# A change to a kernel

A Trainium2 kernel in raw Bass. Each change is traced through the code before it is run; then its result is given, and at the end why.

## The inputs

From the reference program:

~~~python
D_MODEL = 2048
BATCH = 1
SEQ = 512
DEPTH = 1
SB_HEADS = 8
SB_HEAD_DIM = 128
SB_WIDTH = SB_HEADS * SB_HEAD_DIM
SB_BLOCK = 128
HG_HEADS = 8
HG_KEY_DIM = 128
HG_VAL_DIM = 128
HG_K_WIDTH = HG_HEADS * HG_KEY_DIM
HG_V_WIDTH = HG_HEADS * HG_VAL_DIM
HG_CHUNK = 64
IN_COLS = 3 * SB_WIDTH + 2 * HG_K_WIDTH + 2 * HG_V_WIDTH + 2 * D_MODEL
D_FF = 5632
CONV_WIDTH = 3
EPS = 1e-6
kernel_name = "hybrid_stickbreaking_hgrn2_convffn"
_drawn_inputs = setup_inputs
def setup_inputs(seed: int = 0) -> dict:
    key = jax.random.key(seed)
    ks = jax.random.split(key, 16)
    f32 = jnp.float32
    nrm = lambda k, shape, s: jax.random.normal(k, shape, f32) * s
    return {
        "x": nrm(ks[0], (BATCH, SEQ, D_MODEL), 1.0),
        "g_mix": 1.0 + nrm(ks[1], (DEPTH, D_MODEL), 0.02),
        "w_in": nrm(ks[2], (DEPTH, D_MODEL, IN_COLS), D_MODEL ** -0.5),
        "g_q": 1.0 + nrm(ks[3], (DEPTH, SB_HEAD_DIM), 0.02),
        "g_k": 1.0 + nrm(ks[4], (DEPTH, SB_HEAD_DIM), 0.02),
        "lb_logits": nrm(ks[5], (DEPTH + 1, HG_K_WIDTH), 0.5),
        "g_hg_out": 1.0 + nrm(ks[6], (DEPTH, HG_VAL_DIM), 0.02),
        "p_a": nrm(ks[7], (DEPTH, SB_WIDTH, D_MODEL), SB_WIDTH ** -0.5),
        "p_b": nrm(ks[8], (DEPTH, HG_V_WIDTH, D_MODEL), HG_V_WIDTH ** -0.5),
        "w_o": nrm(ks[9], (DEPTH, D_MODEL, D_MODEL), D_MODEL ** -0.5),
        "g_ffn": 1.0 + nrm(ks[10], (DEPTH, D_MODEL), 0.02),
        "w_up": nrm(ks[11], (DEPTH, D_MODEL, 2 * D_FF), D_MODEL ** -0.5),
        "conv_w": nrm(ks[12], (DEPTH, CONV_WIDTH, 2 * D_FF), CONV_WIDTH ** -0.5),
        "conv_b": nrm(ks[13], (DEPTH, 2 * D_FF), 0.02),
        "w_down": nrm(ks[14], (DEPTH, D_FF, D_MODEL), D_FF ** -0.5),
    }
def setup_inputs(seed=0):
    import zlib
    import numpy as np
    out = dict(_drawn_inputs(seed))
    spreads = {}
    factors = {'g_mix': 4.102,
     'g_q': 28.393,
     'g_k': 26.674,
     'lb_logits': 2.908,
     'g_hg_out': 8.0,
     'g_ffn': 13.263,
     'conv_b': 13.085}
    for name, (base, spread) in spreads.items():
        noise = np.random.default_rng([zlib.crc32(name.encode()), seed]).standard_normal(out[name].shape)
        drawn = base * np.exp(spread * noise) if base else spread * noise
        out[name] = __import__('jax').numpy.asarray(drawn.astype(out[name].dtype))
    for name, factor in factors.items():
        out[name] = (out[name] * factor).astype(out[name].dtype)
    return out
~~~

## The kernel

This version passes the check below. Parts that the changes do not touch are left out, as marked.

~~~python
import numpy as np
import concourse.bass as bass
from concourse import mybir
F32 = mybir.dt.float32
F32R = mybir.dt.float32r
I32 = mybir.dt.int32
ALU = mybir.AluOpType
ACT = mybir.ActivationFunctionType
P = 128
SEQ = 512
DM = 2048
KT = DM // P
HEADS = 8
# ... lines 14 to 18 left out
UK = 8
UC = UK * P
WSLOTS = 4
# ... lines 22 to 26 left out
HEAD_UNITS = 14
HEAD_TILES = 7
HEADS_PER_BODY = 2
BODY1 = HEADS_PER_BODY * HEAD_UNITS
UNITS1 = HEADS * HEAD_UNITS
UNITS2 = 2 * KT
# ... lines 33 to 39 stand in the diff
START_P = START_G + 2 * GATE_TILES
START2 = START_P + PAIR_SLOTS
RAWS, PLACES = 3, 3
FOURTH = 11
START3 = START2 + UNITS2
START4 = START3 + UNITS3
HALF = SEQ // 2
KP = KT // 2
CYCLE = KP + GROUP
RING = 6
SC = 4 * P
WC = 7 * P
# ... lines 52 to 54 left out
XS = [(0, 1), (1, 2), (2, 3), (3, 4)] + [(k, k + 2) for k in range(4, KT, 2)]
WARM, HALVED = 14, 3
ROUNDED = 2
def feed_forward_slots():
# ... lines 59 to 74 left out
                ("down", [(c + 1, d - 1, GROUPS_F[10], False, True)])]
    slots += pair(8)
    slots += [("down", [whole(c, 11), whole(c + 1, 11)]) for c in range(0, 8, 2)]
# ... lines 78 to 84 stand in the diff
assert [t[1] for t in TABLE[:NPRE]] == [f for f in range(3) for _ in range(KP)] and NPRE % RING == 0
assert SLOTS == 528
DOWNS = sorted((d, c) for t in TABLE if t[0] == "down" for c, d, _, _, last in t[1] if last)
# ... lines 88 to 97 left out
WIDE_PAIRS = GATE_PAIRS
# ... lines 99 to 101 left out
TILES_G = HEADS * HEAD_TILES
# ... lines 103 to 105 left out
P_MIX, P_FFN, P_CONV = 0, KT, 2 * KT
P_LB0 = P_CONV + 2 * FT * 4
P_LB1 = P_LB0 + HEADS
P_GQ = P_LB1 + HEADS
P_GK, P_GH = P_GQ + 1, P_GQ + 2
# ... lines 111 to 117 stand in the diff
    return sum(raw_place(i) == raw_place(j) for i in range(j + 1))
class Steps:
    def __init__(self, eng, sem):
# ... lines 121 to 124 left out
    def wait(self, back=0):
        self.eng.wait_ge(self.sem, self.base + (self.n - back))
def build_program(nc, x_t, wstream, wgates, wslots, wfirst, params, out_t):
    gates_dram = nc.dram_tensor("gates_scratch", (KT, 2, P, SEQ), F32, kind="Internal").ap()
    sums_dram = nc.dram_tensor("sums_scratch", (NGATE + NPRE, P, WC), F32, kind="Internal").ap()
    base = (nc.sbuf_base + 63) // 64 * 64
    T = SEQ * 4
# ... lines 132 to 136 left out
    g_raw = [sb(f"g_raw{j}", WC, 4 * WC * j) for j in range(RAWS)]
# ... lines 138 to 142 left out
    R3 = R2 + KT * T
    R4 = R3 + KT * T
    u_both = sb("u_both", 2 * KT * SEQ, R1, F32R)
    u_hi, u_lo = u_both[:, 0:KT * SEQ], u_both[:, KT * SEQ:2 * KT * SEQ]
# ... lines 147 to 156 left out
    SP = NZ + 3 * P
# ... lines 158 to 169 left out
    kn_hi, kn_lo = (sb(n, 2 * P, 32 * 1024 + 2 * T + j * 8 * P, F32R) for j, n in enumerate(("kn_hi", "kn_lo")))
    assert 2 * T + 16 * P <= 8 * NP
    S = sb("S", NB * SEQ, at)
    cq = sb("cq", 6 * P, at + NB * T)
    kc = sb("kc", SEQ, at + NB * T + 4 * 6 * P)
    pre = sb("pre", SEQ, at + NB * T + 4 * 6 * P + T)
    suf = sb("suf", SEQ, at + NB * T + 4 * 6 * P + 2 * T)
    assert at + NB * T + 4 * 6 * P + 3 * T <= R4
    tile = [R4 + j * T for j in range(12)]
# ... lines 179 to 181 left out
    TOP = ROW[2]
    S_hi, S_lo = sb("S_hi", TOP, 40 * 1024, F32R), sb("S_lo", TOP, 40 * 1024 + 4 * TOP, F32R)
    v_hi2, v_lo2 = sb("v_hi2", 2 * P, 40 * 1024 + 8 * TOP, F32R), sb("v_lo2", 2 * P, tile[3], F32R)
# ... lines 185 to 191 stand in the diff
    g_parts = sb("g_parts", 2 * KT * SEQ, R1)
    g_out = [sb(f"g_out{j}", SEQ, tile[10 + j]) for j in range(2)]
    g_in = [sb(f"g_in{j}", 2 * SEQ, tile[2 * j]) for j in range(2)]
    xr = [sb(f"xr{j}", SEQ, tile[j]) for j in range(2)]
    hb = [sb(f"hb{j}", SEQ, tile[10 + j]) for j in range(2)]
    c0 = R4 + 12 * T
# ... lines 198 to 241 left out
    par = sb("par", NPAR, c0)
    c0 = (c0 + 4 * NPAR + 31) // 32 * 32
    lb = sb("lb", 4 * HEADS, c0)
    c0 += 16 * HEADS
# ... lines 246 to 250 left out
    ntri, nones, nmask = (sb(n, P, tile[j]) for j, n in enumerate(("ntri", "nones", "nmask")))
    banks = nc.alloc_psum_tensor("bank", [P, 8 * SEQ], F32)
# ... lines 253 to 259 stand in the diff
    w_hi_ready, w_ready = sem("w_hi_ready"), sem("w_ready")
    unit_done = sem("unit_done")
    tile_out = sem("tile_out")
    par_mix_in, par_in = sem("par_mix_in"), sem("par_in")
    x_arrived = [sem(f"x_arrived{j}") for j in range(len(XS))]
# ... lines 265 to 271 left out
    sq_hi_ready, sq_ready, ssq_done, ms_ready, rs_ready = (
        sem("sq_hi_ready"), sem("sq_ready"), sem("ssq_done"), sem("ms_ready"), sem("rs_ready"))
# ... lines 274 to 278 left out
    mix_done, sig_ready, silu_done = sem("mix_done"), sem("sig_ready"), sem("silu_done")
    S_hi_ready, S_lo_ready, v_lo_ready = sem("S_hi_ready"), sem("S_lo_ready"), sem("v_lo_ready")
    xl_ready, lev_done, sel_ready, cross_ready = (
        sem("xl_ready"), sem("lev_done"), sem("sel_ready"), sem("cross_ready"))
    yb_ready, diagonal_taken = sem("yb_ready"), sem("diagonal_taken")
    prod_ready, prod_hi_ready, prod_lo_ready = sem("prod_ready"), sem("prod_hi_ready"), sem("prod_lo_ready")
    u_raw_ready, t_hi_ready, t_kp_ready = sem("u_raw_ready"), sem("t_hi_ready"), sem("t_kp_ready")
    gw_step, gw_sums, gate_step = sem("gw_step"), sem("gw_sums"), sem("gate_step")
# ... lines 287 to 299 left out
    p1_ready, up_out, first_out, a_ready, dve4_step = (
        sem("p1_ready"), sem("up_out"), sem("first_out"), sem("a_ready"), sem("dve4_step"))
# ... lines 302 to 313 left out
    def col(t, j):
        return t[:, bass.ds(j, 1)] if not isinstance(j, int) else t[:, j:j + 1]
# ... lines 316 to 342 left out
    def own_blocks(t):
        a = t[:, 4 * P:4 * P + 1]
        first = bass.AP(tensor=a.tensor, offset=a.offset, ap=[list(a.ap[0]), [3 * P, 2], [1, 2 * P]])
# ... lines 346 to 361 left out
        _, at_, width = KINDS[t - 1]
# ... lines 363 to 378 left out
    def gate_unit(k):
        return WSLOTS + START_P + KP * (k + 1)
# ... lines 381 to 394 left out
    with nc.Block() as block:
        @block.sync
        def _(sp_):
            def load_unit(n, slot):
                sp_.dma_start(w_raw[slot][:, :], wstream[n, :, :]
                              if isinstance(n, int) else wstream[bass.ds(n, 1), :, :]
                              .rearrange("o p c -> (o p) c")).then_inc(w_in_slot[slot], 16)
# ... lines 402 to 405 left out
            HC = UC // 2
            def load_half(n, half):
                here = slice(half * HC, (half + 1) * HC)
                sp_.dma_start(w_raw[n][:, here], wstream[n, :, here]).then_inc((half_in, w_in_slot)[half][n], 16)
            sp_.dma_start(par[:, 0:KT], params[:, 0:KT]).then_inc(par_mix_in, 16)
            load_half(0, 0)
            for e, (k0, k1) in enumerate(XS):
                sp_.dma_start(x_in[:, k0 * SEQ:k1 * SEQ], x_t[:, k0 * SEQ:k1 * SEQ]).then_inc(x_arrived[e], 16)
# ... lines 414 to 423 left out
            sp_.dma_start(par[:, KT:NPAR], params[:, KT:NPAR]).then_inc(par_in, 16)
            load_unit(3, 3)
            with sp_.Fori(1, START_P // WSLOTS) as r:
                for slot in range(WSLOTS):
                    sp_.wait_ge(unit_done, r * WSLOTS + (slot + 1))
                    load_unit(r * WSLOTS + slot, slot)
            for lane in range(LANES):
                sp_.wait_ge(sums_step[3][lane], 16 * (NGATE // LANES))
            for j in range(PAIR_SLOTS):
                raw = raw_place(j)
                if j == FOURTH:
                    sp_.wait_ge(t_kp_ready, KP)
                elif j < RAWS:
                    sp_.wait_ge(unit_done, WSLOTS + START_P - (3, 3, 2)[j])
# ... lines 438 to 453 stand in the diff
                    sp_.wait_ge(unit_done, r * WSLOTS + (slot + 1))
                    load_unit(r * WSLOTS + (slot - PAIR_SLOTS), slot)
            for lane in range(LANES):
                sp_.wait_ge(sums_step[3][lane], 16 * ((NGATE + NPRE) // LANES))
            for n in range(NPRE):
                if n < RING:
                    sp_.wait_ge(unit_done, WSLOTS + START4 - WSLOTS + min(n, WSLOTS - 1) + 1)
                else:
                    sp_.wait_ge(slot_done, n - RING + 1)
                sp_.dma_start(w4_raw[n % RING][:, :], sums_dram[NGATE + n, :, :]).then_inc(w4_in[n % RING], 16)
            with sp_.Fori(NPRE // RING, SLOTS // RING) as r:
                for ring in range(RING):
                    sp_.wait_ge(slot_done, r * RING + (ring + 1 - RING))
# ... lines 467 to 469 left out
            for e in range(d + 1 - STAGES, d + 1):
                _, done, value = stage_of(e)
                sp_.wait_ge(done, value)
            sp_.wait_ge(slot_done, SLOTS - RING)
            sp_.dma_start(part_sum[:, :], out_t[:, c * SEQ:]).then_inc(part_sum_in, 16)
            sp_.wait_ge(last_ready, 1)
            sp_.dma_start(out_t[:, c * SEQ:(c + 1) * SEQ], last_out[:, 0:SEQ]).then_inc(last_stored, 16)
            for half in range(2):
                at_ = SEQ + HALF * half
                sp_.wait_ge(last_ready, 2 + half)
                sp_.dma_start(out_t[:, c * SEQ + at_:c * SEQ + at_ + HALF],
                              last_out[:, at_:at_ + HALF]).then_inc(last_stored, 16)
            sp_.wait_ge(last_stored, 16 * 3)
        @block.gpsimd
        def _(pool):
# ... lines 485 to 511 left out
            def first_sums(stage_, batch):
                if stage_ > 0:
                    for lane in range(LANES):
                        pool.wait_ge(sums_step[stage_ - 1][lane], 16 * (BATCH // LANES) * (batch + 1))
                for n in range(batch * BATCH, (batch + 1) * BATCH):
# ... lines 517 to 519 left out
                    def at_(j, k=1):
                        return sums_dram[n, :, j * P:(j + k) * P]
                    if stage_ == 0:
                        pool.dma_start(sums_dram[n, :, :], wfirst[n, :, :]).then_inc(done, 16)
                    if stage_ == 1:
                        pool.dma_start(at_(S1, 2), at_(A22, 2), accum_op=ALU.add).then_inc(done, 16)
                    if stage_ == 2:
                        pool.dma_start(at_(S2), at_(S1), accum_op=ALU.add).then_inc(done, 16)
                    if stage_ == 3:
# ... lines 529 to 536 stand in the diff
            def load_gates(c, j):
                src = gates_dram[c, :, :, :] if isinstance(c, int) else \
                    gates_dram[bass.ds(c, 1), :, :, :].rearrange("o a p c -> (o a) p c")
                pool.dma_start(g_in[j][:, :].rearrange("p (a c) -> p a c", a=2),
                               src.rearrange("a p c -> p a c")).then_inc(gate_in[j], 16)
            for g in range(GATES):
                if g == GATES - 2:
                    for j in range(2):
                        pool.wait_ge(gate_stored[j], 16 * 2)
                    pool.wait_ge(unit_done, gate_unit(GATE_PAIRS - 1) - 1)
# ... lines 547 to 556 left out
            for j in range(2):
                pool.wait_ge(m_raw_ready, KT)
                pool.dma_start(xr[j][:, :], x_t[:, j * SEQ:(j + 1) * SEQ]).then_inc(xr_in[j], 16)
            with pool.Fori(0, KT // 2 - 1) as r:
                for j in range(2):
                    pool.wait_ge(tile_out, r * 2 + (2 + TILES3 + j + 1))
                    pool.dma_start(cols(out_t, r * 2 + j), hb[j][:, :]).then_inc(h_stored[j], 16)
                    pool.dma_start(xr[j][:, :], cols(x_t, r * 2 + (j + 2))).then_inc(xr_in[j], 16)
# ... lines 565 to 585 left out
        def _(act):
            steps = Steps(act, act_step)
            def split_hi(n, slot, arrived):
                act.wait_ge(w_in_slot[slot], arrived)
                act.wait_ge(unit_done, n + 1)
                act.activation(w_hi[slot][:, :], w_raw[slot][:, :], ACT.Copy).then_inc(w_hi_ready, 1)
# ... lines 592 to 604 left out
            HC = UC // 2
            def first_hi(n, half):
                here = slice(half * HC, (half + 1) * HC)
                act.wait_ge((half_in, w_in_slot)[half][n], 16)
                act.activation(w_hi[n][:, here], w_raw[n][:, here],
                               ACT.Copy).then_inc((half_hi, w_hi_ready)[half], 1)
# ... lines 611 to 615 left out
            for k in range(KT):
                for e, (k0, _) in enumerate(XS):
                    if k == k0:
                        act.wait_ge(x_arrived[e], 16)
                act.activation(cols(u_hi, k), cols(x_in, k), ACT.Copy,
                               scale=col(par, P_MIX + k)).then_inc(u_hi_ready, 1)
# ... lines 622 to 639 left out
            act.activation(lb[:, 0:2 * HEADS], lb[:, 2 * HEADS:4 * HEADS], ACT.Exp).then_inc(lb_exp, 1)
# ... lines 641 to 643 left out
            def inv_sqrt_start(ready, value, done):
# ... lines 645 to 647 left out
                act.activation(rs[:, :], rs[:, :], ACT.Exp, scale=-0.5).then_inc(done, 1)
            def squares_of(x):
                steps.did(act.activation(sq[:, :], x, ACT.Square))
                steps.wait()
                act.activation(sq_hi[:, :], sq[:, :], ACT.Copy).then_inc(sq_hi_ready, 1)
            def head_steps(i, hh, p):
# ... lines 654 to 662 left out
                def values(k):
                    act.wait_ge(vt_done, per(2, k))
                    act.activation(v_tok[:, :], misc_b[:, :], ACT.Copy)
                    act.activation(v_hi2[:, :], misc_b[:, 0:2 * P], ACT.Copy).then_inc(vt_ready, 1)
# ... lines 667 to 678 left out
                if p == (8 if late else 4):
                    inv_sqrt_start(ms_ready, nth("k"), rs_ready)
                    if per(1, 0) >= ROUNDED:
                        act.wait_ge(qk_ready, per(2, 1))
                        act.activation(qn_hi[:, :], qn[:, :], ACT.Copy).then_inc(prod_hi_ready, 1)
                if late and p == 9:
                    values(1)
                if p == 6 + 3 * late:
                    if per(1, 0) >= ROUNDED:
                        act.wait_ge(qk_ready, per(2, 2))
                        act.activation(kn_hi[:, :], kn[:, 0:2 * P], ACT.Copy).then_inc(prod_hi_ready, 1)
# ... lines 690 to 697 left out
                if p == 7 + 3 * late:
                    act.wait_ge(sp_ready, per(1, 1))
                    act.wait_ge(later_ready, per(1, 1))
                    act.activation(sp_hi[:, :], sp[:, :], ACT.Copy).then_inc(sp_hi_ready, 1)
# ... lines 702 to 714 left out
                if p == 12 + late:
                    act.wait_ge(mix_done, per(2, 1))
                    act.activation(cols(y_raw, per(1, 0)), misc_a[:, :], ACT.Copy).then_inc(act_step, 1)
                    steps.n += 1
                if p == 12 + late:
                    values(2)
                    act.wait_ge(prod_ready, per(2, 2))
                    act.activation(prod_hi[:, :], prod[:, :], ACT.Copy).then_inc(prod_hi_ready, 1)
# ... lines 723 to 726 left out
                if p == 16 + late:
# ... lines 728 to 730 left out
                    act.activation(S[:, 2 * SEQ + 3 * P:3 * SEQ], Z[3][:, 2 * P:3 * P],
                                   ACT.Copy).then_inc(cross_ready, 1)
                if p == 18 + late:
# ... lines 734 to 737 left out
                    ins.then_inc(S_hi_ready, 1)
                if p == 19 + late:
                    act.wait_ge(mix_done, per(2, 2))
# ... lines 741 to 745 left out
            def phase1_body(i):
                for hh in range(HEADS_PER_BODY):
                    for p in range(HEAD_UNITS):
                        early = i == 0 and hh == 1
                        if not (early and p in (3, 5)):
                            split_ahead(0, i, BODY1, hh * HEAD_UNITS + p)
                        if early and p in (2, 4):
                            split_ahead(0, i, BODY1, hh * HEAD_UNITS + p + 1)
                        if not i == hh == 0:
                            head_steps(i, hh - 1, HEAD_UNITS + p)
                        head_steps(i, hh, p)
# ... lines 757 to 766 stand in the diff
                act.wait_ge(gate_step, GATE_STEPS * k)
                for c, b in enumerate(gate_banks(k)):
                    if c < 6:
                        act.wait_ge(early_done, 6 * k + c + 1)
                    else:
# ... lines 772 to 777 stand in the diff
            YC = GROUP * SEQ
            def y_high(c):
                if c == 0:
# ... lines 781 to 787 stand in the diff
                if u + LEAD < 2 * GATE_TILES:
                    split_ahead(START_G, 0, 0, u)
                if u == 2 * GATE_TILES - 1:
                    gate_hi(0)
# ... lines 792 to 799 stand in the diff
                if j + 2 < PAIR_SLOTS:
                    gate_hi(j + 2)
# ... lines 802 to 812 stand in the diff
            with act.Fori(0, KT // 2) as i:
                for c in range(2):
                    for p in range(2):
                        split_ahead(START2, i, 2 * 2, 2 * c + p)
# ... lines 817 to 819 left out
                        if p == 1:
                            act.wait_ge(m_raw_ready, i * 2 + (c + 1))
                            act.activation(cols(m_hi, i * 2 + c), cols(m_raw, i * 2 + c),
                                           ACT.Copy).then_inc(m_hi_ready, 1)
            def tile3(c):
# ... lines 825 to 829 left out
                act.activation(v_raw[i % 3][:, at_:at_ + SEQ], hb[c % 2][:, :], ACT.Copy,
                               scale=col(par, P_FFN + c)).then_inc(v_raw_ready, 1)
                act.activation(sq[:, :], hb[c % 2][:, :], ACT.Square).then_inc(h_sq_ready, 1)
            def hi_kp(i):
                act.wait_ge(t_ready, KP + i + 1)
                act.activation(v_hi[i][:, 0:3 * HALF], v_raw[i % 3][:, 0:3 * HALF], ACT.Copy)
                act.activation(v_hi[i][:, 3 * HALF:VC], t_raw[:, :], ACT.Copy).then_inc(v_hi_ready, 1)
            def hi_slot(n):
                if exists(n):
# ... lines 839 to 844 left out
                    act.activation(w4_hi[ring][:, 0:width], w4_raw[ring][:, 0:width], ACT.Copy).then_inc(w4_hi_ready, 1)
# ... lines 846 to 854 left out
            act.wait_ge(unit_done, WSLOTS + START4 - 2)
# ... lines 856 to 861 left out
            def p1_copy(n, f):
# ... lines 863 to 869 left out
                act.activation(g_sum[:, 0:HALF], bank[b0][:, 0:HALF], ACT.Copy).then_inc(p1_ready, 1)
            def low_halves(f, late):
                if late:
                    act.wait_ge(slot_done, START_F[f] + KP)
                    act.wait_ge(s_raw_ready, f)
                    act.activation(part_list(late_sum, 4), bank_halves(EARLY, 7, 1),
                                   ACT.Copy).then_inc(low_copied, 1)
                else:
                    act.wait_ge(early_done, 6 * WIDE_PAIRS + f - WIDE + 1)
                    act.wait_ge(up_out, f - 1)
                    act.activation(part_list(early_sum, EARLY), bank_halves(0, EARLY, 1),
                                   ACT.Copy).then_inc(low_copied, 1)
            def n_since(n, f):
                return n - (START_F[f] + KP)
            def conv_term(n, f, which):
# ... lines 885 to 889 left out
                act.activation((y_gate, y_val)[which][:, :], a_pad[which][:, PAD:PAD + SEQ], ACT.Identity,
                               scale=col(par, at_ + 2), bias=col(par, at_ + 3)).then_inc(conv_start, 1)
# ... lines 892 to 894 left out
            def s_high(n, f):
                act.wait_ge(s_raw_ready, (f + 1))
                act.activation(s_hi[f % 8][:, :], s_raw[f % 8][:, :], ACT.Copy).then_inc(s_hi_ready, 1)
            def take_down(n, d, slots_done):
# ... lines 899 to 903 left out
                act.activation(stage_of(d)[0][:, :], down_bank(d)[:, :], ACT.Copy).then_inc(down_out, 1)
            act.sem_inc(down_out, GROUP)
            def position(n):
# ... lines 907 to 919 left out
                if at_ == 1:
                    act.wait_ge(sumsq_ready, 2)
                    act.activation(h_sq_hi[:, :], og[:, :], ACT.Copy).then_inc(x_sq_ready, 1)
                if at_ == 2:
                    act.wait_ge(unit_done, WSLOTS + START4)
# ... lines 925 to 989 left out
        def _(dve):
# ... lines 991 to 1005 left out
            HC = UC // 2
            def first_lo(n, half):
                here = slice(half * HC, (half + 1) * HC)
# ... lines 1009 to 1033 left out
            for j, at_ in enumerate((P_LB0, P_LB1)):
                dve.tensor_tensor(lb[:, (2 + j) * HEADS:(3 + j) * HEADS], par[:, at_:at_ + HEADS],
                                  lb[:, 0:HEADS], ALU.subtract).then_inc(lb_max, 1)
# ... lines 1037 to 1155 left out
            def head_steps(i, hh, p, taken=False):
                def per(a, b):
                    return i * (HEADS_PER_BODY * a) + (hh * a + b)
                def take(t, out):
                    dve.wait_ge(unit_done, per(HEAD_UNITS, WSLOTS + (4 if late and t < 2 else 2 * t + 2)))
# ... lines 1161 to 1203 left out
                if p in SUMSQ[late]:
# ... lines 1205 to 1208 left out
                    dve.wait_ge(ssq_done, nth(k))
# ... lines 1210 to 1216 left out
                if p == (8 if late else 5):
                    normed("k", kn[:, :], col(par, P_GK)).then_inc(qk_ready, 1)
# ... lines 1219 to 1292 left out
                if p == 15 and not late:
                    dve.wait_ge(mix_done, per(2, 1))
# ... lines 1295 to 1309 left out
                if p == 23:
# ... lines 1311 to 1314 left out
                    dve.tensor_tensor(yb, yb, og[:, :], ALU.mult).then_inc(yb_ready, 1)
            def take_first(i, hh):
                t = hh * HEAD_TILES
                steps.wait()
                dve.wait_ge(unit_done, i * BODY1 + hh * HEAD_UNITS + WSLOTS + 2)
                dve.tensor_tensor(qn[:, :], bank[t % 2][:, :], r_tok[:, :], ALU.mult).then_inc(tile_out, 1)
                dve.wait_ge(mix_done, 1)
# ... lines 1322 to 1327 left out
            def phase1_body(i):
                for hh in range(HEADS_PER_BODY):
                    for p in range(HEAD_UNITS):
# ... lines 1331 to 1335 left out
                        if select_first:
                            head_steps(i, hh - 1, HEAD_UNITS + p)
                            gate_product(i, hh - 1)
                        split_ahead(0, i, BODY1, hh * HEAD_UNITS + p)
                        if second:
                            low_first()
                        if not i == hh == 0 and not select_first:
                            head_steps(i, hh - 1, HEAD_UNITS + p)
                        head_steps(i, hh, p, taken=second)
            for i in range(HEADS // HEADS_PER_BODY):
                phase1_body(i)
            def gate_tile(t):
                j = t % 2
                if t > 1:
# ... lines 1350 to 1363 stand in the diff
                dve.wait_ge(t_kp_ready, kp)
                dve.tensor_tensor(part(t_raw, 0), part(u, 1), part(u, 0), ALU.subtract).then_inc(t_step, 1)
                dve.tensor_tensor(part(t_raw, 1), part(u, 3), part(u, 1), ALU.subtract)
                dve.wait_ge(t_step, 2 * kp + 1)
                dve.tensor_tensor(part(t_raw, 2), part(u, 3), part(t_raw, 0), ALU.subtract).then_inc(t_step, 1)
                dve.wait_ge(t_step, 2 * kp + 2)
                dve.tensor_tensor(part(t_raw, 3), part(u, 2), part(t_raw, 2), ALU.subtract).then_inc(t_ready, 1)
            def low_sums(kp):
                dve.wait_ge(t_hi_ready, kp + 1)
# ... lines 1373 to 1379 stand in the diff
                                  blocks(w, A22, 2).rearrange("p (a c) -> p a c", a=2),
                                  ALU.add).then_inc(gw_step, 1)
                dve.wait_ge(gw_step, u * 2 + 1)
                dve.tensor_tensor(blocks(w, S2), blocks(w, S1), blocks(w, A11), ALU.add).then_inc(gw_step, 1)
                dve.wait_ge(gw_step, u * 2 + 2)
                dve.tensor_tensor(blocks(w, S4), blocks(w, A12), blocks(w, S2), ALU.add).then_inc(gw_sums, 1)
            def gate_lo(j):
                dve.wait_ge(w_hi_ready, START_P + j + 1)
                dve.tensor_tensor(g_lo[j % PLACES][:, :], g_raw[raw_place(j)][:, :],
                                  g_hi[j % PLACES][:, :].bitcast(F32), ALU.subtract).then_inc(w_ready, 1)
            def wide_early(k):
                dve.wait_ge(p1_ready, gate_copies(k) + EARLY)
                dve.tensor_tensor(gate_high(0, EARLY), gate_high(0, EARLY), gate_low(0, EARLY),
                                  ALU.add).then_inc(gate_step, 1)
            def wide_late(k):
                dve.wait_ge(p1_ready, gate_copies(k) + 7)
# ... lines 1396 to 1422 left out
            def y_low(c):
                dve.wait_ge(y_hi_ready, c + 1)
# ... lines 1425 to 1447 stand in the diff
                k, q = j // KP - 1, j % KP
                first = j + 3 < PAIR_SLOTS and (q == KP - 2 or (k >= 0 and q == 0))
                if k >= 0 and q == 0:
                    wide_early(k)
                if first:
                    gate_sums(j + 3)
                if k >= 0 and q == 0:
                    wide_late(k)
                if j == PAIR_SLOTS - 2:
                    y_low(1)
                if j == PAIR_SLOTS - 1:
                    y_low(2)
                    y_low(3)
                if j + 2 < PAIR_SLOTS:
                    gate_lo(j + 2)
                else:
# ... lines 1464 to 1480 stand in the diff
                for c in range(2):
                    for p in range(2):
                        first = isinstance(i, int) and c == 0
                        if not (first and p == 1):
                            split_ahead(START2, i, 2 * 2, 2 * c + p)
                        if first and p == 0:
                            wide_early(GATE_PAIRS - 1)
                            wide_late(GATE_PAIRS - 1)
                            split_ahead(START2, i, 2 * 2, 1)
                            wide_step(GATE_PAIRS - 1)
                            for q in range(1, 4):
                                wide_pair(GATE_PAIRS - 1, q)
# ... lines 1493 to 1495 left out
                        dve.wait_ge(unit_done, i * 4 + (WSLOTS + START2 + 2 * c + p + 1))
# ... lines 1497 to 1512 left out
            def tile3(c):
# ... lines 1514 to 1518 left out
                dve.wait_ge(unit_done, WSLOTS + done)
                dve.tensor_tensor(hb[j][:, :], bank[BANKS3[j]][:, :], xr[j][:, :], ALU.add).then_inc(tile_out, 1)
# ... lines 1521 to 1618 left out
            def combine(n, f):
# ... lines 1620 to 1625 left out
                dve.wait_ge(p1_ready, gate_copies(GATE_PAIRS) + fn + 1)
# ... lines 1627 to 1787 left out
        def _(pe):
# ... lines 1789 to 1805 left out
            def first_products(n, kk0, kk1):
                b, k0, first, last = n % 2, UK * (n // 2), n < 2, n >= 2
# ... lines 1808 to 1818 left out
                if kk1 == UK:
                    ins.then_inc(unit_done, 1)
# ... lines 1821 to 1833 left out
            def mix(out):
# ... lines 1835 to 1846 left out
                ins.then_inc(mix_done, 1)
# ... lines 1848 to 1860 left out
            def head_steps(i, hh, p):
# ... lines 1862 to 1868 left out
                if p in SUMSQ[late] and not (late and p < HEAD_UNITS):
# ... lines 1870 to 1872 left out
                    sum_split_squares().then_inc(ssq_done, 1)
# ... lines 1874 to 1943 left out
            def first_squares(which):
                pe.wait_ge(sq_ready, which + 1)
                sum_split_squares().then_inc(ssq_done, 1)
# ... lines 1947 to 1985 left out
            def gate_highs(j, i0, i1):
                k, kp = divmod(j, KP)
                for i in range(i0, i1):
                    w, x = WIDE_PRODUCTS[i]
                    if kp == 0 and k == 0 and i == 6:
                        pe.wait_ge(tile_out, 2 + TILES_G + GATE_TILES - 1)
                    if kp == 0 and k == 1 and i == 0:
                        pe.wait_ge(tile_out, 2 + TILES_G + GATE_TILES)
                    if kp == 0 and k > 0:
                        pe.wait_ge(p1_ready, gate_copies(k - 1) + i)
# ... lines 1996 to 2008 left out
            def gate_wide(j):
                k, kp = divmod(j, KP)
                n = START_P + j
                if j == 0:
                    pe.wait_ge(ms_ready, 3 * HEADS)
# ... lines 2014 to 2037 left out
            def first_y_unit(p):
                out = bank[BANKS2[p]][:, :]
                block = lambda t, kk: t[p][:, kk * P:(kk + 1) * P]
                pe.wait_ge(w_hi_ready, START2 + p + 1)
# ... lines 2042 to 2049 left out
                pe.wait_ge(w_ready, START2 + p + 1)
                for kk in range(UK):
                    ins = nc.tensor.matmul(out, block(w_lo, kk), cols(y_hi, UK * p + kk), start=False, stop=kk == UK - 1)
                ins.then_inc(unit_done, 1)
            for j in range(PAIR_SLOTS):
                gate_wide(j).then_inc(unit_done, 1)
            last_copies = gate_copies(GATE_PAIRS - 1)
            pe.wait_ge(p1_ready, last_copies)
            for p in range(2):
                if p == 1:
# ... lines 2060 to 2066 stand in the diff
                    pe.wait_ge(tile_out, i * 4 + (TILES2 + p - 1))
                    unit(i * 4 + (START2 + p), p, BANKS2[p], y_hi, y_lo, UK * (p % 2), True, True)
            def unit3(i, p, c, half):
# ... lines 2070 to 2072 left out
                unit(i * 4 + (START3 + p), p, BANKS3[c], m_hi, m_lo, UK * half, half == 0, half == 1)
# ... lines 2074 to 2150 left out
            def in_halves(ring, at_, fs, first):
                for half in range(2):
                    here = slice(HALF * half, HALF * (half + 1))
# ... lines 2154 to 2224 left out
    return np.concatenate([a21, a12, a22, a11], axis=-1).reshape(PAIR_SLOTS, P, SC)
# ... lines 2226 to 2231 left out
    for n, slot in enumerate(TABLE):
# ... lines 2233 to 2237 left out
def whole_slots(slots):
    a21, a12, a22, a11 = (slots[:, :, j * P:(j + 1) * P] for j in range(4))
    return np.concatenate([a12, a12, a22, a11, a21, a21, a11], axis=2)
def channels(a):
    return a.reshape(-1, P).T
def kernel(x, g_mix, w_in, g_q, g_k, lb_logits, g_hg_out, p_a, p_b, w_o, g_ffn, w_up, conv_w, conv_b, w_down):
    import concourse.bacc as bacc
    from concourse.bass_utils import run_bass_kernel_spmd
    f = lambda a: np.asarray(a)
    x, g_mix, w_in, g_q, g_k, lb_logits, g_hg_out, p_a, p_b, w_o, g_ffn, w_up, conv_w, conv_b, w_down = map(
        f, (x, g_mix, w_in, g_q, g_k, lb_logits, g_hg_out, p_a, p_b, w_o, g_ffn, w_up, conv_w, conv_b, w_down))
    taps = np.stack([channels(a) for a in (conv_w[0, 0], conv_w[0, 1], conv_w[0, 2], conv_b[0])], axis=2)
    params = np.concatenate([channels(g_mix[0]), channels(g_ffn[0]), taps.reshape(P, -1),
                             channels(lb_logits[0]), channels(lb_logits[1]),
                             channels(g_q[0]), channels(g_k[0]), channels(g_hg_out[0])], axis=1)
    wslots = slot_stream(w_up[0], w_down[0])
    gates = gate_slots(w_in[0])
# ... lines 2255 to 2263 stand in the diff
    args = [nc.dram_tensor(n, a.shape, F32, kind="ExternalInput").ap() for n, a in arrays.items()]
    out = nc.dram_tensor("out_t", (P, KT * SEQ), F32, kind="ExternalOutput").ap()
    build_program(nc, *args, out)
    got = run_bass_kernel_spmd(nc, [arrays], core_ids=[0]).results[0]["out_t"]
    return got.reshape(P, KT, SEQ).transpose(2, 1, 0).reshape(1, SEQ, DM)
~~~

## The check

Each version is built for the chip and then run in the instruction-level simulator with its race detector on. The run must end, and the outputs must be finite and agree with the reference within bounds. A version can fail by a data race, a semaphore race, a deadlock, NaN or inf, wrong values, a read of memory that it has not written, or a refusal by the build. The simulator fills memory that was never written with NaN and refuses most reads of bytes that still belong to an earlier tile. The race detector takes semaphore waits and drains, with what follows from them, as order. Queue order serves between TensorE's matmuls and transposes, except in the row-tile case below; on another engine it does not order a compute instruction's write after an earlier compute instruction's read, whatever the distance. It also counts as data races, when nothing orders them, two engines on one PSUM bank and 32-partition quadrant, reads included; two matmuls from different row tiles of one tiling mode into one bank and quadrant; and two Pool instructions in which different Q7 cores both read or both write the same 16 partitions, the cores being counted from each operand's start partition. A wait on an engine's compute instruction covers its earlier compute instructions. Most reads of SBUF or PSUM bytes last written under another tensor's name are refused, padding included.

## Change 1, to the kernel above

~~~diff
--- before.py
+++ after.py
@@ -33,7 +33,7 @@
 UNITS3 = 2 * KT
 GROUP = 4
 GATES = 2 * KT
-GATE_TILES = 8
+GATE_TILES = 6
 GATE_PAIRS = (GATES - GATE_TILES) // 2
 PAIR_SLOTS = GATE_PAIRS * (KT // 2)
 START_G = UNITS1
@@ -78,7 +78,9 @@
     return slots + pair(10) + pair(12) + pair(14)
 TABLE = feed_forward_slots()
 SLOTS = len(TABLE)
-NPRE, NGATE, BATCH = 24, PAIR_SLOTS // 2, 12
+SUMMED = sorted([*range(0, PAIR_SLOTS, 2), 1, 3])
+UNSUMMED = [j for j in range(PAIR_SLOTS) if j not in SUMMED]
+NPRE, NGATE, BATCH = 24, len(SUMMED), 6
 LANES = 3
 UPS = [sum(t[0] == "up" for t in TABLE[NPRE:n]) for n in range(SLOTS + 1)]
 START_F = [TABLE.index(("up", f, 0)) for f in range(FT)]
@@ -111,7 +113,8 @@
 NPAR = P_GQ + 3
 EXP_LN_SET, SIGMOID_SET = 6, 2
 SUMSQ = [{2: "q", 4: "k", 21: "out"}, {6: "q", 7: "k", 21: "out"}]
-T_UNITS = [5, 6, 8, 10, 11, 12, 14]
+X_LOADS = {4: (0, 1, 2), 5: (3, 4, 5), 7: (6,), 10: (7,)}
+T_FIRST = 4
 def raw_place(j):
     return j % RAWS if j < FOURTH else (3, 2, 0, 1)[(j - FOURTH) % 4]
 def raw_loads(j):
@@ -185,7 +188,7 @@
     assert 8 * TOP + 8 * P <= 8 * 1024
     sq_lo = sb("sq_lo", SEQ, tile[4], F32R)
     sq_hi = sb("sq_hi", SEQ, 32 * 1024 + 8 * NP, F32R)
-    t_at = [R3 + j * 4 * T for j in range(4)] + [32 * 1024, 40 * 1024, tile[0], tile[4]]
+    t_at = [R3 + j * 4 * T for j in (0, 1, 3, 2)] + [40 * 1024, tile[0], 32 * 1024, tile[4]]
     t_both = [sb(f"t_both{j}", 4 * SEQ, a, F32R) for j, a in enumerate(t_at)]
     t_hi, t_lo = [t[:, 0:2 * SEQ] for t in t_both], [t[:, 2 * SEQ:4 * SEQ] for t in t_both]
     u_raw = [sb(f"u_raw{j}", 2 * SEQ, a) for j, a in enumerate(t_at)]
@@ -253,7 +256,7 @@
     bank = [banks[:, j * SEQ:(j + 1) * SEQ] for j in range(8)]
     Z = bank[2:6]
     misc_a, misc_b = bank[6], bank[7]
-    BANKS2, BANKS3 = [6, 7, 4, 5], [6, 7]
+    BANKS2, BANKS3 = [5, 6, 7, 4], [6, 7]
     sem = nc.alloc_semaphore
     w_in_slot = [sem(f"w_in_slot{j}") for j in range(WSLOTS)]
     g_raw_in = [sem(f"g_raw_in{j}") for j in range(RAWS + 1)]
@@ -438,16 +441,16 @@
                 else:
                     before = j - RAWS - (j > FOURTH)
                     sp_.wait_ge(w_ready, START_P + before + 1)
-                if j % 2 == 0:
-                    sp_.dma_start(g_raw[raw][:, :], sums_dram[j // 2, :, :]).then_inc(g_raw_in[raw], 16)
+                if j in SUMMED:
+                    sp_.dma_start(g_raw[raw][:, :], sums_dram[SUMMED.index(j), :, :]).then_inc(g_raw_in[raw], 16)
                 else:
-                    sp_.dma_start(g_raw[raw][:, 0:SC], wgates[j // 2, :, :]).then_inc(g_raw_in[raw], 16)
+                    sp_.dma_start(g_raw[raw][:, 0:SC], wgates[UNSUMMED.index(j), :, :]).then_inc(g_raw_in[raw], 16)
             for slot in range(WSLOTS):
                 if slot == 0:
                     sp_.wait_ge(w_ready, START2 - 1)
                 else:
                     sp_.wait_ge(w_ready, START2)
-                    sp_.wait_ge(unit_done, START2 + slot + 1)
+                    sp_.wait_ge(unit_done, WSLOTS + START2 - (slot == 1))
                 load_unit(START_P + slot, slot)
             with sp_.Fori(START2 // WSLOTS + 1, START4 // WSLOTS) as r:
                 for slot in range(WSLOTS):
@@ -529,8 +532,8 @@
                         pool.dma_start(at_(S4), at_(S2), accum_op=ALU.add).then_inc(done, 16)
             batches = (NGATE + NPRE) // BATCH
             for turn in range(batches + 3):
-                if turn < HEADS:
-                    pool.wait_ge(unit_done, WSLOTS + turn * HEAD_UNITS + 10)
+                if turn < 2 * HEADS:
+                    pool.wait_ge(unit_done, WSLOTS + turn // 2 * HEAD_UNITS + (3, 10)[turn % 2])
                 for stage_ in range(3, -1, -1):
                     if 0 <= turn - stage_ < batches:
                         first_sums(stage_, turn - stage_)
@@ -757,10 +760,10 @@
             for i in range(HEADS // HEADS_PER_BODY):
                 phase1_body(i)
             def gate_hi(j):
-                if j % 2 == 0:
+                if j in SUMMED:
                     act.wait_ge(g_raw_in[raw_place(j)], 16 * raw_loads(j))
                 else:
-                    act.wait_ge(gw_sums, j // 2 + 1)
+                    act.wait_ge(gw_sums, UNSUMMED.index(j) + 1)
                 act.wait_ge(unit_done, WSLOTS + START_P + ((-1, 0, 0)[j] if j < PLACES else j - PLACES + 1))
                 act.activation(g_hi[j % PLACES][:, :], g_raw[raw_place(j)][:, :], ACT.Copy).then_inc(w_hi_ready, 1)
             def gate_copy(k):
@@ -772,6 +775,23 @@
                         act.wait_ge(unit_done, gate_unit(k))
                     act.activation(g_parts.rearrange("p (a x) -> p a x", a=2)[:, :, 2 * c * SEQ + HALF:2 * c * SEQ + SEQ],
                                    bank[b].rearrange("p (a c) -> p a c", a=2), ACT.Copy).then_inc(p1_ready, 1)
+            def load_x(kp):
+                if kp == 0:
+                    act.wait_ge(S_hi_ready, HEADS)
+                if kp == 3:
+                    act.wait_ge(mix_done, 2 * HEADS)
+                if kp == 6:
+                    act.wait_ge(ssq_done, 3 * HEADS)
+                if kp == 7:
+                    act.wait_ge(yb_ready, HEADS)
+                at_ = 2 * kp * SEQ
+                act.dma_start(u_raw[kp][:, :], x_t[:, at_:at_ + 2 * SEQ]).then_inc(x_arrived[kp], 16)
+            def u_again(kp):
+                act.wait_ge(x_arrived[kp], 32)
+                for h in range(2):
+                    here = u_raw[kp][:, h * SEQ:(h + 1) * SEQ]
+                    ins = act.activation(here, here, ACT.Copy, scale=col(par, P_MIX + 2 * kp + h))
+                ins.then_inc(u_raw_ready, 1)
             def high_sums(kp):
                 act.wait_ge(t_ready, kp + 1)
                 act.activation(t_hi[kp][:, :], t_raw[:, :], ACT.Copy).then_inc(t_hi_ready, 1)
@@ -781,7 +801,7 @@
                     steps.wait()
                 if c == 2:
                     act.wait_ge(yb_ready, HEADS)
-                act.wait_ge(unit_done, gate_unit(GATE_PAIRS - 2) + c + 1)
+                act.wait_ge(unit_done, gate_unit(GATE_PAIRS - 2) + (1, 2, 4, 4)[c])
                 act.activation(y_hi[:, c * YC:(c + 1) * YC], y_raw[:, c * YC:(c + 1) * YC],
                                ACT.Copy).then_inc(y_hi_ready, 1)
             for u in range(2 * GATE_TILES):
@@ -792,8 +812,22 @@
                 if u == 0:
                     load_tables(EXP_LN_SET)
                 head_steps(HEADS // HEADS_PER_BODY, -1, HEAD_UNITS + u)
-                if u in T_UNITS:
-                    high_sums(T_UNITS.index(u))
+                k = u - T_FIRST
+                for kp in X_LOADS.get(u, ()):
+                    load_x(kp)
+                if k == 0:
+                    u_again(0)
+                    u_again(1)
+                    high_sums(0)
+                    u_again(2)
+                if 0 <= k < 6:
+                    high_sums(k + 1)
+                if 0 < k < 5:
+                    u_again(k + 2)
+                if k == 6:
+                    u_again(7)
+                if k == 7:
+                    high_sums(7)
             for j in range(PAIR_SLOTS):
                 if j == 0:
                     gate_hi(1)
@@ -802,11 +836,11 @@
                 else:
                     if j + 2 == PAIR_SLOTS:
                         act.wait_ge(w_ready, START2)
+                    if j + 1 == PAIR_SLOTS:
+                        gate_copy(GATE_PAIRS - 1)
                     split_ahead(START_P, 0, 0, j)
-                if j % KP == KP - 1 and j // KP < WIDE_PAIRS:
+                if j % KP == KP - 1 and j + 1 < PAIR_SLOTS:
                     gate_copy(j // KP)
-                if j == 3:
-                    high_sums(KP - 1)
                 if j - (PAIR_SLOTS - KP) in Y_SLOTS:
                     y_high(Y_SLOTS.index(j - (PAIR_SLOTS - KP)))
             load_tables(SIGMOID_SET)
@@ -1350,14 +1384,6 @@
                     dve.wait_ge(gate_stored[j], 16 * (t // 2))
                 dve.wait_ge(unit_done, WSLOTS + START_G + 2 * t + 2)
                 dve.tensor_tensor(g_out[j][:, :], bank[t % 2][:, :], r_tok[:, :], ALU.mult).then_inc(tile_out, 1)
-            def u_whole(kp):
-                if kp == 0:
-                    dve.wait_ge(mix_done, 2 * HEADS)
-                if kp == 2:
-                    dve.wait_ge(ssq_done, 3 * HEADS)
-                at_ = 2 * kp * SEQ
-                dve.tensor_tensor(u_raw[kp][:, :], u_hi[:, at_:at_ + 2 * SEQ].bitcast(F32),
-                                  u_lo[:, at_:at_ + 2 * SEQ].bitcast(F32), ALU.add).then_inc(u_raw_ready, 1)
             def u_sums(kp):
                 u = u_raw[kp]
                 dve.wait_ge(u_raw_ready, kp + 1)
@@ -1373,7 +1399,7 @@
                 dve.tensor_tensor(t_lo[kp][:, :], t_raw[:, :], t_hi[kp][:, :].bitcast(F32),
                                   ALU.subtract).then_inc(t_kp_ready, 1)
             def gate_sums(j):
-                w, u = g_raw[raw_place(j)], j // 2
+                w, u = g_raw[raw_place(j)], UNSUMMED.index(j)
                 dve.wait_ge(g_raw_in[raw_place(j)], 16 * raw_loads(j))
                 dve.tensor_tensor(blocks(w, S1, 2).rearrange("p (a c) -> p a c", a=2),
                                   blocks(w, 0).unsqueeze(1).broadcast_to((P, 2, P)),
@@ -1425,23 +1451,22 @@
                 dve.tensor_tensor(y_lo[:, c * YC:(c + 1) * YC], y_raw[:, c * YC:(c + 1) * YC],
                                   y_hi[:, c * YC:(c + 1) * YC].bitcast(F32), ALU.subtract).then_inc(y_ready, 1)
             for u in range(2 * GATE_TILES):
-                if u in T_UNITS:
-                    kp = T_UNITS.index(u)
-                    u_whole(kp)
-                    if kp > 0:
-                        low_sums(kp - 1)
-                    u_sums(kp)
-                if u == T_UNITS[-1] + 1:
-                    low_sums(KP - 2)
                 if u + LEAD < 2 * GATE_TILES:
                     split_ahead(START_G, 0, 0, u)
-                if u == 2 * GATE_TILES - 2:
-                    gate_sums(1)
                 if u == 2 * GATE_TILES - 1:
                     gate_lo(0)
                 head_steps(HEADS // HEADS_PER_BODY, -1, HEAD_UNITS + u)
                 if u > 0 and u % 2 == 0:
                     gate_tile(u // 2 - 1)
+                k = u - T_FIRST
+                if k == 0:
+                    u_sums(0)
+                if 0 <= k < 7:
+                    low_sums(k)
+                if 0 <= k < 6:
+                    u_sums(k + 1)
+                if k == 7:
+                    u_sums(7)
             for j in range(PAIR_SLOTS):
                 if j == 0:
                     gate_lo(1)
@@ -1464,17 +1489,13 @@
                     split_lo(START_P + j + 2, (j + 2) % WSLOTS)
                 if k >= 0 and q == 0:
                     wide_step(k)
-                if j + 3 < PAIR_SLOTS and j % 2 == 0 and not first:
+                if j + 3 in UNSUMMED and not first:
                     gate_sums(j + 3)
                 if k >= 0 and 0 < q < 4:
                     wide_pair(k, q)
                 if j == 0:
+                    low_sums(KP - 1)
                     gate_tile(GATE_TILES - 1)
-                    u_whole(KP - 1)
-                if j == 2:
-                    u_sums(KP - 1)
-                if j == 4:
-                    low_sums(KP - 1)
                 if j == PAIR_SLOTS - 3:
                     y_low(0)
             def two_branches(i):
@@ -2060,7 +2081,7 @@
                     pe.wait_ge(p1_ready, last_copies + 1)
                 first_y_unit(p)
             for p in range(2, 4):
-                pe.wait_ge(p1_ready, last_copies + 4 + p)
+                pe.wait_ge(p1_ready, last_copies + (2 if p == 2 else 7))
                 unit(START2 + p, p, BANKS2[p], y_hi, y_lo, UK * (p % 2), True, True, y_ready, GROUP)
             with pe.Fori(1, KT // 2) as i:
                 for p in range(4):
@@ -2255,9 +2276,9 @@
     arrays = {
         "x_t": np.ascontiguousarray(x[0].reshape(SEQ, KT, P).transpose(2, 1, 0).reshape(P, KT * SEQ)),
         "wstream": weight_stream(w_in[0], p_a[0], p_b[0], w_o[0]),
-        "wgates": np.ascontiguousarray(gates[1::2]),
+        "wgates": np.ascontiguousarray(gates[UNSUMMED]),
         "wslots": wslots,
-        "wfirst": whole_slots(np.concatenate([gates[::2], wslots[:NPRE]])),
+        "wfirst": whole_slots(np.concatenate([gates[SUMMED], wslots[:NPRE]])),
         "params": np.ascontiguousarray(params),
     }
     nc = bacc.Bacc("TRN2", target_bir_lowering=False, num_devices=1)
~~~

### Trace

1. The hunks in order.
- GATE_TILES goes from 8 to 6, which shifts START_P, START2 and all later bases.
- SUMMED and UNSUMMED are added; NGATE and BATCH change.
- T_UNITS gives way to X_LOADS and T_FIRST.
- `t_at` is permuted.
- BANKS2 is reordered.
- SP indexes gate loads through SUMMED and UNSUMMED, and the waits for slots 1 to 3 change.
- Pool paces its turns twice per head.
- ACT gets `load_x` and `u_again`, new `y_high` waits, and a moved last `gate_copy`.
- DVE loses `u_whole`, and its t sums move.
- PE's `last_copies` waits change.
- The host arrays `wgates` and `wfirst` follow the new lists.

2. Constants. GATE_PAIRS = (32-6)/2 = 13 and PAIR_SLOTS = 104. START_G = 112, START_P = 124, START2 = 228, START3 = 260, START4 = 292. All are multiples of 4, so `START_P // WSLOTS` = 31 loads units up to 123, and slot parity holds. SUMMED is 52 evens plus 1 and 3, so NGATE = 54; UNSUMMED is 5, 7, ..., 103, which is 50 entries. 54+24 = 78 = 13 batches of 6.

3. Do the Pool sums count right? Each lane gets 6/3 = 2 DMAs per batch, so the wait `16 * (BATCH // LANES) * (batch + 1)` is exact. Stages run 3 down to 0, so the previous stage's next batch is not yet issued at the wait. SP waits 16*18 and later 16*26, both whole batches (9 and 13). Turns run 0 to 15, and the pacing covers all 16, the last at 4+98+10 = 112 units. The Trainium skill says only the full 16 per DMA means landed; that concerns the SP wait, since batch 9's stage 3 may overlap batch 8's. The lane assignment is in lines 517 to 519, left out, so that wait is not settled further; the batch-and-lane form itself is untouched.

4. Gate slot bookkeeping. `gate_sums(j + 3)` runs at j = 2 (slot 5, index 0), 4, 6 (`first`, slot 9), 8 (`first`, slot 11), up to j = 100 (slot 103, index 49). At j = 0 slot 3 is summed, and q is 0 with k = -1, so nothing runs. `gate_hi(5)` waits `gw_sums` 1, and `gw_step` waits start at 1. Every `first` j is even and at least 6, so `index` never misses. Slot 1 arrives whole, so the removed `gate_sums(1)` is not missed. Whole loads supply WC columns; slot 5 writes SC columns and the sums fill the remainder. This closes.

5. The x reload. `load_x(kp)` writes `u_raw[kp]`, [128,1024], from `x_t`; `x_arrived[kp]` goes from 16 to 32, and there are ten such semaphores. ACT itself waited 16 on each in its first pass, before issuing the second. `u_again` waits 32, scales both halves in place by P_MIX columns 2kp and 2kp+1, and increments once. `u_sums` waits `kp + 1`. The value is x*g_mix, which is what u_hi+u_lo stood for. All accesses use the name `u_raw` until `t_hi` overwrites those bytes.

6. Can ACT and DVE block each other? At u=4 ACT issues loads 0, 1, 2, then u_again 0 and 1, `high_sums(0)`, u_again 2, `high_sums(1)`. DVE does u_sums 0, low_sums 0, u_sums 1. Each need is produced earlier on the other queue. At u=5 ACT waits `mix_done` 16 in `load_x(3)`, after its head step 19; in the non-late form that step waits the same value. u_again 3 follows high_sums 2, whose u_sums 2 needs `u_raw_ready` 3, set at u=4. At u=9, u_sums 6 needs u_again 6, issued at u=8. At u=10 `load_x(7)` waits `yb_ready` 8, which DVE sets at p=23, u=9. At u=11 u_sums 7 and high_sums 7 meet; low_sums 7 comes at j=0, before SP's `t_kp_ready` KP matters at slot 11. No cycle appears.

7. Who still uses the bytes the reload overwrites? kp 4 sits at 40K, over S_hi and part of S_lo; it waits for the last mix. kp 6 at 32K covers kn_hi and, in its upper part, sq_hi; it waits `ssq_done` 24. kp 7 at tile[4] covers sq_lo and waits `yb_ready`. kp 5 at tile[0] has v_lo2 at tile[3] in its low half, written well after the mix.

kp 0, 1, 2 at R3, R3+4T and R3+12T wait only `S_hi_ready` 8. DVE subtracts S_hi from S after that, so is S there? `at` is left out, but the assert bounds it: with four blocks `at` is at most R3+7.5T, and S would lie in the middle. The swap that puts kp 3, which waits for the mix, at R3+8T fits. t_lo 0 and 1 are written after `t_hi_ready`, which follows `t_ready`, which covers DVE's earlier reads. The exact overlap stays unseen.

8. PSUM banks. PE waits `gate_copies(k - 1) + i` before product i, so product i takes the bank of copy i-1 and product 0 the free one. The bank list therefore shifts by one per pair. From the old BANKS2, pair 11 held 7,0,1,2,3,4,5 with 6 free. Pair 12 then holds 6,7,0,1,2,3,4 with 5 free. New units: bank 5 at last_copies, bank 6 at +1, bank 7 at +2, bank 4 at +7. All match. At the front, pair 0 takes bank 0 at i=6 and pair 1 bank 1, and tile_out waits of GATE_TILES-1 and GATE_TILES cover tiles 4 and 5. BANKS3 now meets BANKS2[1] and [2]; unit3's wait is in lines 2070 to 2072, left out.

9. The tail. `y_high` waits 224 + (1,2,4,4): units of pair 12 with kp below 1, 2, 4, 4. If y_hi lies over R3 in order, chunk 2 meets t[3] and chunk 3 meets t[2], so the values cover what the permutation asks. Pool's gate loads over tile[0..3] now meet t[5], and the wait gate_unit(12)-1 = 231 covers kp 6.

SP slots 1 to 3 wait 231 or 232, that is, wide units 102 and 103. PE needs for those only gate_hi and gate_lo 102 and 103, issued by j=101. ACT's `gate_copy(12)` at j=103 needs gate steps of pair 11, done at j=96 to 98, then unit 232. DVE's y_low(2) and y_low(3) wait only ACT's y_high, which does not wait on DVE's later split. No loop.

10. Host arrays: `gates[UNSUMMED]` has 50 rows and `wfirst` 54+24 = 78, matching `sums_dram`. Both are indexed consistently.

11. Weighing: counts, banks and orders agree wherever printed. The riskiest new access is the DMA into `u_raw[0..2]` after only `act.wait_ge(S_hi_ready, HEADS)`, where a race would show if a live buffer lay there; the printed closing line is that wait together with the swapped `t_at`. The forecast is a pass, with a data race as the main alternative.

Verdict before the run: it passes the check (chance of passing: 69 in 100).

### Result

The version passed the check. It also gave the right result on a Trainium2 chip.

## Why change 1 passed

A near version failed with a data race:

~~~text
RaceCondition: Single-core race (core 0)
WRITE(w_raw1_50) without proper synchronization with prior op READ(g_hi0_64) which is PE instruction #4970, but this WRITE is only synchronized with PE instructions through #4963. The current op is SDMA packets on HWDGE queue of SP (qSPDynamicHW) engines 0,1,2,3,4,5,6,7,8,9,10,11,12,13,14,15 (#244 on engine 0).
Prior Instruction I-19240 :  PE Matmult out=[dt.float32@bank_set+2048:[[4096, 128], [1, 512]]] in=[dt.float32r@u_both_70_set+6912:[[16384, 128], [8192, 2], [1, 256]], dt.float32r@g_hi0_64_set:[[896, 128], [1, 128]]] start_tensor_calc=False stop_tensor_calc=False tile_size=(128, 128) tile_position=(0, 0) 
[cut]
~~~

From that version to this one:

~~~diff
--- before.py
+++ after.py
@@ -257,5 +257,5 @@
     Z = bank[2:6]
     misc_a, misc_b = bank[6], bank[7]
-    BANKS2, BANKS3 = [6, 7, 4, 5], [6, 7]
+    BANKS2, BANKS3 = [5, 6, 7, 4], [6, 7]
     sem = nc.alloc_semaphore
     w_in_slot = [sem(f"w_in_slot{j}") for j in range(WSLOTS)]
@@ -451,5 +451,5 @@
                 else:
                     sp_.wait_ge(w_ready, START2)
-                    sp_.wait_ge(unit_done, START2 + slot + 1)
+                    sp_.wait_ge(unit_done, WSLOTS + START2 - (slot == 1))
                 load_unit(START_P + slot, slot)
             with sp_.Fori(START2 // WSLOTS + 1, START4 // WSLOTS) as r:
@@ -837,6 +837,8 @@
                     if j + 2 == PAIR_SLOTS:
                         act.wait_ge(w_ready, START2)
+                    if j + 1 == PAIR_SLOTS:
+                        gate_copy(GATE_PAIRS - 1)
                     split_ahead(START_P, 0, 0, j)
-                if j % KP == KP - 1 and j // KP < WIDE_PAIRS:
+                if j % KP == KP - 1 and j + 1 < PAIR_SLOTS:
                     gate_copy(j // KP)
                 if j - (PAIR_SLOTS - KP) in Y_SLOTS:
@@ -2080,5 +2082,5 @@
                 first_y_unit(p)
             for p in range(2, 4):
-                pe.wait_ge(p1_ready, last_copies + 4 + p)
+                pe.wait_ge(p1_ready, last_copies + (2 if p == 2 else 7))
                 unit(START2 + p, p, BANKS2[p], y_hi, y_lo, UK * (p % 2), True, True, y_ready, GROUP)
             with pe.Fori(1, KT // 2) as i:
~~~

The easiest break is the reuse of gate storage by `load_unit(START_P + slot, slot)` at the end of the gate phase. The message shows that w_raw1 shares bytes with g_hi0.

By the code, `g_hi[j % PLACES]` with PLACES = 3 and PAIR_SLOTS = 104 puts slot 102 in place 0 and slot 103 in place 1. Slot j raises unit_done to 4 + 124 + j + 1, so PE has finished with g_hi0 only at 231.

The near version's `START2 + slot + 1` gives 230 for slot 1, one unit short. With 96 slots the same formula was exact: START2 was 224, the wait was 226, and slot 93, the last in place 0, ended at 4 + 128 + 94 = 226.

`sp_.wait_ge(w_ready, START2)` does not help: it counts DVE splits, not PE reads. The message fits: the write follows PE only through #4963, while read #4970 is seven instructions later. That the read belongs to slot 102 is likely, since the message prints no slot.

`WSLOTS + START2 - (slot == 1)` gives 231 for slot 1 and 232 for slots 2 and 3, which covers slot 103. The deciding rule, that a wait on PE covers only what completed by its value, comes from the check and the message. A near-version race at slot 2 was not run.

The trace in hindsight. Step 9 decided it, but only in part. It found that the SP waits of 231 and 232 mean wide units 102 and 103, yet tested them only for a loop and never asked which g_hi place those units read. Step 11 then named `u_raw[0..2]` as the riskiest access.

Step 3 is false in "4+98+10 = 112 units": 112 is the unit_done value, which starts 4 high, so 108 units.

Step 7 is false in "covers kn_hi and, in its upper part, sq_hi" for the reload: u_raw[6] is 4096 bytes from 32K, kn_hi starts at 32K + 4096, and sq_hi no lower than 32K + 6144. The later t_both reaches kn_hi.

The four blocks of S, the bank lists and the y_hi place rested on left-out lines. The pass settles the u_raw and bank doubts in the simulator.

To carry over. When a change alters how many slots rotate through a ring of buffers, recompute which place the last slots use, and check each wait that hands those bytes to another tensor against the last reader's semaphore value.
